# A change to a kernel

A Trainium2 kernel in Tile. Each change is traced through the code before it is run; then its result is given, and at the end why.

## The inputs

From the reference program:

~~~python
D_MODEL = 1024
BATCH = 1
SEQ = 1024
DEPTH = 2
CHUNK = 64
Q_BLOCK = 128
N_MIXERS = 2
N_A_LAYERS = (DEPTH + 1) // 2
N_B_LAYERS = DEPTH // 2
FOX_HEADS = 16
FOX_HEAD_DIM = D_MODEL // FOX_HEADS
GLA_HEADS = 4
GLA_DK = D_MODEL // 2
GLA_DV = D_MODEL
GLA_HK = GLA_DK // GLA_HEADS
GLA_HV = GLA_DV // GLA_HEADS
GLA_RANK = 16
GLA_TAU = 16.0
FFN_HIDDEN = int(math.ceil(8 * D_MODEL / 3 / 256) * 256)
N_MOD = 6
EPS = 1e-6
kernel_name = "fox_gla_adaln_hybrid_trunk"
_drawn_inputs = setup_inputs
def setup_inputs(seed: int = 0) -> dict:
    key = jax.random.key(seed)
    ks = jax.random.split(key, 20)
    f32 = jnp.float32
    def nrm(k, shape, fan_in, mult=1.0):
        return jax.random.normal(k, shape, f32) * (mult * fan_in ** -0.5)
    D = D_MODEL
    fox_cols = 3 * D + FOX_HEADS
    gla_cols = 2 * GLA_DK + 2 * GLA_DV + GLA_RANK
    return {
        "x": jax.random.normal(ks[0], (BATCH, SEQ, D), f32),
        "c": jax.random.normal(ks[1], (BATCH, D), f32),
        "ada_w": nrm(ks[2], (DEPTH, D, N_MOD * D), D, 0.5),
        "ada_b": 0.01 * jax.random.normal(ks[3], (DEPTH, N_MOD * D), f32),
        "norm1_g": 1.0 + 0.02 * jax.random.normal(ks[4], (DEPTH, D), f32),
        "norm2_g": 1.0 + 0.02 * jax.random.normal(ks[5], (DEPTH, D), f32),
        "ffn_w_in": nrm(ks[6], (DEPTH, D, 2 * FFN_HIDDEN), D),
        "ffn_w_out": nrm(ks[7], (DEPTH, FFN_HIDDEN, D), FFN_HIDDEN),
        "fox_w_in": nrm(ks[8], (N_A_LAYERS, D, fox_cols), D),
        "fox_b_f": jax.random.uniform(ks[9], (N_A_LAYERS, FOX_HEADS), f32, 1.0, 4.0),
        "fox_w_out": nrm(ks[10], (N_A_LAYERS, D, D), D),
        "gla_w_in": nrm(ks[11], (N_B_LAYERS, D, gla_cols), D),
        "gla_w_a2": nrm(ks[12], (N_B_LAYERS, GLA_RANK, GLA_DK), GLA_RANK),
        "gla_b_a": 0.1 * jax.random.normal(ks[13], (N_B_LAYERS, GLA_DK), f32),
        "gla_g_o": 1.0 + 0.02 * jax.random.normal(ks[14], (N_B_LAYERS, GLA_DV), f32),
        "gla_w_out": nrm(ks[15], (N_B_LAYERS, GLA_DV, D), GLA_DV),
        "final_g": 1.0 + 0.02 * jax.random.normal(ks[16], (D,), f32),
    }
def setup_inputs(seed=0):
    import zlib
    import numpy as np
    out = dict(_drawn_inputs(seed))
    spreads = {}
    factors = {'ada_b': 3.433,
     'norm1_g': 6.463,
     'norm2_g': 6.647,
     'gla_b_a': 5.56,
     'gla_g_o': 8.0,
     'final_g': 2.865}
    for name, (base, spread) in spreads.items():
        noise = np.random.default_rng([zlib.crc32(name.encode()), seed]).standard_normal(out[name].shape)
        drawn = base * np.exp(spread * noise) if base else spread * noise
        out[name] = __import__('jax').numpy.asarray(drawn.astype(out[name].dtype))
    for name, factor in factors.items():
        out[name] = (out[name] * factor).astype(out[name].dtype)
    return out
~~~

## The kernel

This version passes the check below. Parts that the changes do not touch are left out, as marked.

~~~python
from collections import deque
from contextlib import ExitStack, contextmanager
import concourse.bass as bass
import concourse.tile as tile
from concourse import mybir
from concourse._compat import with_exitstack
from concourse.masks import make_identity
F32 = mybir.dt.float32
FR = mybir.dt.float32r
BF16 = mybir.dt.bfloat16
I32 = mybir.dt.int32
AF = mybir.ActivationFunctionType
ALU = mybir.AluOpType
P = 128
S = 1024
# ... lines 16 to 22 left out
NB = S // (2 * CH)
EPS = 1e-6
NSLOT = 54
class Ring:
# ... lines 27 to 30 left out
    def __call__(self, shape, dtype, name):
        s = self.q.popleft()
        self.q.append(s)
# ... lines 34 to 39 left out
def trunk(ctx, tc, x, c, ada_w, ada_b, norm1_g, norm2_g, ffn_w_in, ffn_w_out,
# ... lines 41 to 46 left out
    big = ctx.enter_context(tc.tile_pool(name="big", bufs=1))
# ... lines 48 to 50 left out
    def ps_rings(*counts):
        r, i = [], 0
        for n in counts:
            r.append(Ring(psp, [f"b{j}" for j in range(i, i + n)]))
# ... lines 55 to 63 left out
    class Views:
        def __init__(self, slots, n, shape, nm, dtype=F32):
            self.v = []
            for s in slots:
                t = big.tile([P, n] + shape, dtype, tag=s, name=f"{nm}_{s}")
# ... lines 69 to 85 left out
    ENG = {"P": mybir.EngineType.PE, "D": mybir.EngineType.DVE, "A": mybir.EngineType.Activation,
           "G": mybir.EngineType.Pool, "S": mybir.EngineType.SP}
    def in_order(n):
        last = {}
        for i in nc.cur_bb.bb.instructions[n:]:
            for e, t in ENG.items():
# ... lines 92 to 96 left out
    def weave(a, ta, b, tb, lags=None):
# ... lines 98 to 101 left out
        while a_on or b_on:
            n = len(bb)
            if a_on and (not b_on or ca * tb <= cb * ta):
# ... lines 105 to 107 left out
                for e, h in hist.items():
                    new = [i for i in bb[n:] if i.engine == ENG[e]]
                    h.append(new[-1] if new else h[-1] if h else None)
            else:
# ... lines 112 to 114 left out
                for e, h in hist.items():
# ... lines 116 to 142 left out
    def enter_ffn():
        sl = list(ws.q)
        opr_["r"], opr_["sg"] = Ring(big, sl[:6]), sl[6:]
# ... lines 146 to 150 left out
        opr_["x"] = Views(list(wr.q), 2, [HALF], "xv").v
    def enter_out():
        sl = list(ws.q)
        opr_["r"], opr_["sg"] = Ring(big, sl[2:]), sl[:2]
        opr_["n"] = [0, 0]
        opr_["x"] = Views(list(wr.q), 2, [HALF], "xv").v
        opr_["a"] = opr_["x"] + Views(sl[:2], 2, [HALF], "wa").v
# ... lines 158 to 166 left out
    def leave_ffn():
        if opr_:
            ws.q = deque(opr_["sg"] + list(opr_["r"].q))
            opr_.clear()
    def load_w(src, name, ws=ws, later=False):
        srcs = src if isinstance(src, tuple) else (src,)
        kk, m = srcs[0].shape[0] // P, sum(s_.shape[1] for s_ in srcs)
        raw = wr([P, kk, m], F32, name)
        c0 = 0
        for s_ in srcs:
            nc.sync.dma_start(raw[:, :, c0:c0 + s_.shape[1]], s_.rearrange("(k p) m -> p k m", p=P))
            c0 += s_.shape[1]
        leave_ffn()
        w = Pair(ws([P, kk, m], FR, name + "h"), ws([P, kk, m], FR, name + "l"))
# ... lines 181 to 200 left out
    def behind_one(e, at):
# ... lines 202 to 204 left out
        for i in bb[n:]:
            if i.engine == ENG[e]:
                tc.add_manual_dep(i, at.name, mybir.DependencyInfo(
                    mybir.DependencyClass.NoSync, mybir.DependencyReason.DATA), reason="order")
    @contextmanager
    def behind_all():
# ... lines 211 to 213 left out
        for i in bb[n:]:
            for e, at in split_after.items():
                if i.engine == ENG[e]:
                    tc.add_manual_dep(i, at.name, mybir.DependencyInfo(
                        mybir.DependencyClass.NoSync, mybir.DependencyReason.DATA), reason="order")
    def load_w16(src, name, ws=ws, later=False):
        raw = wr([P, 8, 16], F32, name)
        nc.sync.dma_start(raw, src.rearrange("(k p) m -> p k m", p=P))
        w = ws([P, 8, P], FR, name)
# ... lines 223 to 236 left out
    class Weights:
# ... lines 238 to 241 left out
        def next(self):
            while self.loads and len(self.got) < self.depth:
                f, *a = self.loads.popleft()
                self.got.append(f(*a))
            return self.got.popleft()
# ... lines 247 to 251 left out
        cs = hsl(hf)
# ... lines 253 to 272 left out
    take = lambda n: [fr.popleft() for _ in range(n)]
# ... lines 274 to 285 left out
    bank = lambda i, shape, nm: psp.tile(shape, F32, tag=f"b{i}", name=nm)
# ... lines 287 to 390 left out
    def ada_steps(l, j, acc, raw_of, nt, ahead):
        steps, got = deque(range(32 // nt)), deque()
        def load():
            if not steps:
                return
            n = steps.popleft()
            raw = raw_of([P, nt * 256], F32, f"ada{l}{j}{n}").rearrange("p (t c) -> p t c", t=nt)
            ada_load(raw, l, j, n, nt)
            got.append(raw)
        for _ in range(ahead):
            load()
        for n in range(32 // nt):
# ... lines 403 to 405 left out
            raw = got.popleft()
# ... lines 407 to 421 left out
    class Pace:
        def __init__(self):
            self.q = deque()
            self.at = 0.0
        def __call__(self, t):
            self.at += t
            while self.q and self.at >= 0:
                w = next(self.q[0], None)
                if w is None:
                    self.q.popleft()
                else:
                    self.at -= w
            if not self.q:
                self.at = 0.0
# ... lines 436 to 439 left out
    def ada1_queue(js, acc, raws_):
        r = Cycle(raws_)
        for j in js:
            ada1.q.append(ada_steps(1, j, acc, r, 2, len(raws_) - 1))
# ... lines 444 to 455 left out
    def new_h(nm):
        return [Pair(big.tile([P, S], FR, tag=H_SL[2 * k], name=f"{nm}h{k}"),
                     big.tile([P, S], FR, tag=H_SL[2 * k + 1], name=f"{nm}l{k}")) for k in range(8)]
# ... lines 459 to 466 left out
        cs = slice(4 * hf, 4 * hf + 4)
# ... lines 468 to 508 left out
    xT_d = tc.dram_tile([8, P, S], F32, name="xT_d")
# ... lines 510 to 528 left out
    def h_rb():
# ... lines 530 to 532 left out
        rbs.append(rb)
    def rb_copy():
        t = big.tile([P, HALF], F32, tag=rb_sl, name="rbs")
        nc.scalar.copy(t, rbs[0])
        rbs.append(t)
# ... lines 538 to 554 left out
    def first_acc(hf):
        return [(w, bank(3 * hf + i, [P, HALF], f"{nm}s{hf}"))
                for i, (nm, w) in enumerate((("f", wf), ("q", wq0), ("k", wk0)))]
# ... lines 558 to 573 left out
    def rms_cols(ss, nm, psr, n=4):
        ss.sums(psr)
        sp = ss.sp
        sp_ins.append(last_ins())
        rs = sm.tile([P, n], F32, tag="rs", name=f"rs{nm}")
        nc.vector.tensor_scalar(rs, sp, 1.0 / D, EPS, op0=ALU.mult, op1=ALU.add)
        nc.gpsimd.tensor_tensor(rs, rs, mhalf[:, 0:n], op=ALU.pow)
        root_ins.update(D=last_of("D"), G=last_of("G"))
        return rs
    def rms_rows(ss, nm, psr):
        return rms_spread(rms_cols(ss, nm, psr), nm, psr)
    def rms_spread(rs, nm, psr):
        rb = psr([P, HALF], F32, f"rb{nm}")
        for t in range(4):
            nc.tensor.matmul(rb[:, psl(t)], rs[:, t:t + 1].to_broadcast([P, P]), ident, start=True, stop=True)
        rb_ins.append(last_ins())
        return rb
    def norm_half(xs, ss, hs, l, hf, psr, tmp, rest=None):
        rb = rms_rows(ss, f"{l}0{hf}", psr)
        gates = [(SPM, sp_ins[-1]), (RBM, last_ins())]
        cs = hsl(hf)
# ... lines 595 to 597 left out
                nc.scalar.activation(hi, y, AF.Identity, bias=mcol(l, 0, k))
                nc.vector.scalar_tensor_tensor(lo, y, mcol(l, 0, k), hi.bitcast(F32),
                                               op0=ALU.add, op1=ALU.subtract)
            else:
                nc.scalar.activation(y, y, AF.Identity, scale=acol(l, 0, k), bias=mcol(l, 0, k))
                nc.scalar.copy(hi, y)
                nc.gpsimd.tensor_sub(lo, y, hi.bitcast(F32))
        for k in range(8):
            y = tmp()
            if k % 2 == 0:
                nc.vector.scalar_tensor_tensor(y, xs[k][:, cs], acol(l, 0, k), rb, op0=ALU.mult, op1=ALU.mult)
            else:
                nc.vector.tensor_mul(y, xs[k][:, cs], rb)
            if rest is not None and k > 4:
                rest.append(lambda k=k, y=y: parts(k, y))
            else:
                parts(k, y)
        return gates
    class SumSq:
        def __init__(self, v, hf, late, one=True):
            w = slice(256 * (hf % 2), 256 * (hf % 2) + 256) if hf > 1 else slice(0, HALF)
            self.v = [v[i][:, w] for i in ((1, 3, 2, 5, 7, 6, 3, 4) if hf else range(8))]
            self.late = late
            self.n, self.done = (2 if hf > 1 else 4), 0
            self.roots = [self.v[0]] + ([] if one else self.v[6:] if hf > 1 else self.v[6:7])
        def sums(self, psr, upto=None):
            if not self.done:
                self.sp = psr([P, self.n], F32, "sp")
            upto = len(self.roots) if upto is None else upto
            for i in range(self.done, upto):
                for t in range(self.n):
                    nc.tensor.matmul(self.sp[:, t:t + 1], self.roots[i][:, psl(t)], ones, start=i == 0 and t == 0,
                                     stop=i == len(self.roots) - 1 and t == self.n - 1)
                if i < len(self.roots) - 1:
                    self.ahead = last_ins()
            self.done = upto
        def __call__(self, m, xk):
            v = self.v
            nc.scalar.activation(v[m], xk, AF.Square)
            if self.late == 0:
                if 0 < m < 9 - len(self.roots):
                    nc.vector.tensor_add(v[0], v[0], v[m])
                return
            if m > 4 and self.late == LATE1:
                if m == 5:
                    nc.vector.tensor_add(v[4], v[4], v[5])
                    nc.vector.tensor_add(v[0], v[0], v[4])
                elif len(self.roots) == 1:
                    nc.vector.tensor_add(v[0], v[0], v[m])
                elif m == 7:
                    nc.vector.tensor_add(v[6], v[6], v[7])
                return
            d = 1
            while m & d:
                (nc.gpsimd if d == 1 and m < 4 else nc.vector).tensor_add(v[m - 2 * d + 1], v[m - 2 * d + 1], v[m - d + 1])
                d *= 2
    class SumFew(SumSq):
        def __init__(self, v, hf):
            w = slice(256 * (hf % 2), 256 * (hf % 2) + 256) if hf > 1 else slice(0, HALF)
            a = [v[i][:, w] for i in ((1, 2, 3, 0) if hf else range(4))]
            self.v = [a[0]] + [a[1 + i % 3] for i in range(7)]
            self.n, self.done = (2 if hf > 1 else 4), 0
            self.roots = [a[0]] + {0: [], 1: [self.v[6]], 2: [], 3: self.v[6:]}[hf]
        def __call__(self, m, xk):
            v = self.v
            nc.scalar.activation(v[m], xk, AF.Square)
            if 0 < m < 8 - (0 if len(self.roots) == 1 else 2):
                nc.vector.tensor_add(v[0], v[0], v[m])
            elif m == 7 and len(self.roots) == 2:
                nc.vector.tensor_add(v[6], v[6], v[7])
    fr = deque(fl)
    vring = Ring(big, take(8))
    qk_free = deque(take(8) + s1_sl)
    qk_all = list(qk_free)
    cumr = Ring(big, take(2))
    lpr = Ring(big, take(3))
    ptr = Ring(big, take(4))
    otr = Ring(big, take(2))
    assert not fr
    sr, tr, orr, pj = ps_rings(2, 3, 1, 2)
# ... lines 678 to 694 stand in the diff
        nc.scalar.mul(QA[0:64, cs], ps[0:64, :], SC)
        nc.scalar.mul(QB[64:128, cs], ps[64:128, :], SC)
        nc.vector.scalar_tensor_tensor(QA[64:128, cs], ps[0:64, :], SC, QA[0:64, cs].bitcast(F32),
                                       op0=ALU.mult, op1=ALU.subtract)
        nc.vector.scalar_tensor_tensor(QB[0:64, cs], ps[64:128, :], SC, QB[64:128, cs].bitcast(F32),
                                       op0=ALU.mult, op1=ALU.subtract)
# ... lines 701 to 708 stand in the diff
        nc.scalar.copy(KB[0:64, cs], ps[64:128, :])
        nc.vector.tensor_sub(KLA[0:64, cs], ps[0:64, :], KA[0:64, cs].bitcast(F32))
        nc.vector.tensor_sub(KLB[64:128, cs], ps[64:128, :], KB[64:128, cs].bitcast(F32))
    def w_loads(wmat, lo, w=P):
        return [(load_w, wmat[:, lo:lo + w], f"w{lo}_")]
    def v_loads(wmat, lo):
        return [(load_w, wmat[psl(k0, 4), lo:lo + 256], f"wv{lo}_{k0}") for k0 in (0, 4)]
    def out_loads(wmat, k0, kc):
        mw = 1024 // kc
        return [(load_w, wmat[psl(k0, kc), m0:m0 + mw], f"wo{k0}_{m0}") for m0 in range(0, D, mw)]
    NPR = NFH // 2
    ODS = (3, 4, 4)
    OD, OC = ODS[0], len(ODS)
    OAT = [sum(ODS[:c_]) for c_ in range(OC)]
    def is_raw(nm_, i):
        return nm_ in ("T3", "T4")
    GROUPS = [(kind, i) for i in range(NPR) for kind in (0, 1)]
    OGROUPS = [(2 + c_, i) for c_ in range(OC) for i in range(4)]
    def op_tile(shape, nm):
        return opr_["r"]([P, 2] + shape, FR, nm)
    def as_pair(t):
        return Pair(t[:, 0], t[:, 1])
    def depth(gr):
        return 4 if gr[0] < 2 else ODS[gr[0] - 2]
    def op_raw(l, gr, abs_, ring=0):
        if not opr_:
            enter_ffn()
        n = depth(gr)
        c0 = (gr[0] * FH if gr[0] < 2 else 0) + gr[1] * 2 * P
        k0 = 0 if gr[0] < 2 else 2 * OAT[gr[0] - 2]
        w = (ffn_w_in if gr[0] < 2 else ffn_w_out)[l]
        for ab in abs_:
            r = raw_view(ring)[:, 0:n * P].rearrange("p (k m) -> p k m", k=n)
            c1 = c0 + ab[0] * P
            if gr[0] < 2:
                src = w[psl(k0 + n * ab[1], n), c1:c1 + P].rearrange("(k p) m -> p k m", p=P)
            else:
                src = w[psl(k0, 2 * n), c1:c1 + P].rearrange("(k h p) m -> h p k m", h=2, p=P)[ab[1]]
            nc.sync.dma_start(r, src)
            raws.setdefault(gr, {})[ab] = r
    def op_block(l, gr, ab, *after):
        t = op_tile([depth(gr), P], f"o{l}{gr[0]}{gr[1]}{ab[0]}{ab[-1]}")
        split(t[:, 0], t[:, 1], raws[gr][ab])
        for a in after:
            op_raw(l, *a)
        return as_pair(t)
    def op_sums(l, gr, *after):
        r = raws[gr]
        a11, a21, a22 = r[A11], r[A21], r[A22]
        n = depth(gr)
        s1 = opr_["s1"][:, 0:n * P].rearrange("p (k m) -> p k m", k=n)
        r["s"] = s1
        nc.gpsimd.tensor_add(s1, a21, a22)
        nc.gpsimd.tensor_sub(a21, a11, a21)
        nc.gpsimd.tensor_sub(a11, s1, a11)
        t = op_tile([n, P], f"o{l}{gr[0]}{gr[1]}s")
        split(t[:, 0], t[:, 1], s1)
        for a in after:
            op_raw(l, *a)
        return as_pair(t)
    def make_s4(gr):
        r = raws[gr]
        nc.gpsimd.tensor_sub(r[A12], r[A12], r[A11])
    def op_s2(l, gr):
        w = op_block(l, gr, A11)
        r = raws[gr]
        nc.gpsimd.tensor_sub(r["s"], r[A11], r[A12])
        return w
    def op_s24(l, gr):
        w = op_block(l, gr, A11)
        make_s4(gr)
        return w
    def op_a12(l, gr):
        w = op_block(l, gr, A12)
        make_s4(gr)
        return w
    def op_first(l, gr, ab, *loads):
        for a in loads:
            op_raw(l, *a)
        return op_block(l, gr, ab)
# ... lines 789 to 793 left out
    def ow_sums(g, ring):
# ... lines 795 to 807 left out
        for nms, r in (((7, 5), raw[1]), ((6, 3), raw[0])):
            d = tc.dram_tile([P, 2, 4, P], F32, name=f"ow{g}{nms[0]}")
            nc.sync.dma_start(d, r)
            ow_d.update({(nm_, g): d[:, j] for j, nm_ in enumerate(nms)})
# ... lines 812 to 832 left out
    def ffn_loads(l):
# ... lines 834 to 840 left out
        for a, n in zip(gs, gs[1:] + [None]):
# ... lines 842 to 874 left out
    zt = lpr([16, S], F32, "zt")
    nbf = cst.tile([16, 1], F32, name="nbf")
    nc.vector.tensor_scalar(nbf, bf, -1.0, None, op0=ALU.mult)
    ze = lpr([16, S], F32, "ze")
    cum = lpr([16, S], F32, "cum")
# ... lines 880 to 883 left out
        cs = hsl(hf)
# ... lines 885 to 893 left out
    def v_split(g, tp, ps):
        v = vring([P, 2, 4, 2, 64], FR, f"v{g}{tp}")
        parts = v.rearrange("p t h a d -> p (t h) a d")
        split(parts[:, :, 0, :], parts[:, :, 1, :], ps.rearrange("p t (h d) -> p (t h) d", h=4))
        vts[g].append(v)
    cums = {}
    def load_cum(h):
        cums[h] = cumr([P, S], F32, f"cum{h}")
# ... lines 902 to 982 left out
    for n, (d, hf) in enumerate(rest0):
# ... lines 984 to 995 left out
        for p_ in steps.get(n, ()):
# ... lines 997 to 1044 left out
    def scores(u):
        p, a, g = u
        t = qkt[p]
        Qs, K1, KL = (t["QA"], t["KA"], t["KLA"]) if a == 0 else (t["QB"], t["KB"], t["KLB"])
# ... lines 1049 to 1055 left out
        for qi in range(2):
# ... lines 1057 to 1059 left out
            for n_, (k0, k1) in enumerate(zip(cuts, cuts[1:])):
# ... lines 1061 to 1077 left out
    def outputs(u, lps):
# ... lines 1079 to 1083 left out
        def trans(b):
# ... lines 1085 to 1093 left out
            pt = ptr([P, 2, 4, P], FR, f"pt{p}{a}{g}{b}")
            split(pt[:, 0, 0:n, :], pt[:, 1, 0:n, :], tp[:, 0:n, :])
            pts.append(pt)
# ... lines 1097 to 1123 left out
    def finish(u, lps):
        p, a, g = u
        if (a, g) == (0, ORDER[0]):
            oTs[p] = otr([P, S], F32, f"oT{p}")
# ... lines 1128 to 1131 left out
        for a in range(2):
            for g in ORDER:
                u = (p, a, g)
                lps = yield from scores(u)
                if p:
                    ada0p(0.8)
                if pending[0] is not None:
                    yield from finish(*pending[0])
                pending[0] = (u, lps)
        if p == 7:
            yield from finish(*pending[0])
    def chain(*gs):
        for g in gs:
            yield from g
    acc0 = acc_r([P, 2, HALF], F32, "acc0")
    ada0p.q.append(ada_pool(0, 5, acc0[:, 0, 256:512], acc0[:, 1]))
    acc0 = acc0[:, 0, 0:256]
    for j in (2, 3, 4):
        ada0.q.append(ada_steps(0, j, acc0, wr, 4, 0))
    run(v_half(0, 0, gates_end))
    q_evac(accs[1][1][1], qkt[0], 1)
    k_evac(accs[1][2][1], qkt[0], 1)
    run(v_half(0, 1, lambda: split_after.update((e, last_of(e)) for e in "ADG")))
    in_order(begin)
    v_last = last_of("D")
    for p in range(7):
        parts = [qk_proj(p + 1, 0), qk_proj(p + 1, 1)]
        if p < 6:
            parts.insert(1, v_half(p // 2 + 1, p % 2))
        weave(attention(p), 23.0, chain(*parts), 31.0 if p < 6 else 20.8, LAGS)
        load_cum(2 * p + 2)
        load_cum(2 * p + 3)
    ada0.flush()
    ada0p.flush()
    def dump(name, tiles):
        if name in dbg:
            for k in range(8):
                nc.sync.dma_start(dbg[name][k], tiles[k])
    def dump_d(name, src):
        if name in dbg:
            for k in range(8):
                t_ = wr([P, S], F32, f"dump{name}{k}")
                nc.sync.dma_start(t_, src[k])
                nc.sync.dma_start(dbg[name][k], t_)
    def reload_h(src_d, hs, k, nm):
        raw = wr([P, S], F32, f"{nm}{k}")
        nc.sync.dma_start(raw, src_d[k])
        split(hs[k].hi, hs[k].lo, raw)
    def out_chunk(k0, kc, hs, xs, l, j, nm, halves, after=None, before=None, mt=2, behind=None):
        for m in range(8):
            if before is not None:
                yield from before(m)
            if m % mt == 0:
                wt = feed.next()
            ms = psl(m % mt)
            for hf in halves:
                cs = hsl(hf)
                ps = pj([P, width(hf)], F32, f"{nm}{k0}{m}{hf}p")
                for k in range(kc):
                    with ExitStack() as es:
                        for m_, ins in behind or ():
                            if m >= m_ and k == 0:
                                es.enter_context(tc.issue_after(ins))
                        mm3(ps, wt.hi[:, k, ms], wt.lo[:, k, ms], hs[k0 + k].hi[:, cs], hs[k0 + k].lo[:, cs],
                            k == 0, k == kc - 1)
                    yield 0.65
                nc.vector.scalar_tensor_tensor(xs[m][:, cs], ps, mcol(l, j, m), xs[m][:, cs],
                                               op0=ALU.mult, op1=ALU.add)
                if after is not None:
                    after(m, hf)
    def last_chunk(k0, kc, hs, xs, l, j, nm, v, norm, mt=2, each=None, meanwhile=None, one=True):
        behind = None
        for hf in (0, 2, 3) if each else (0, 1):
            sq = SumSq(v, hf, (0 if each else LATE1) if hf else 8, one and hf < 3 or not hf)
            def after(m, h_, sq=sq):
                sq(m, xs[m][:, hsl(h_)])
                if each:
                    each(m, h_)
                if meanwhile:
                    meanwhile()
# ... lines 1212 to 1218 stand in the diff
    def fox_tail():
        for k in range(4):
            reload_h(oT_d, oh, k, "or")
        nc.sync.dma_start(xs[0], xT_d[0])
        def ahead(k):
            if 3 <= k < 6:
                reload_h(oT_d, oh, k + 1, "or")
            if k < 7:
                nc.sync.dma_start(xs[k + 1], xT_d[k + 1])
            yield 0.01
        yield from out_chunk(0, 4, oh, xs, 0, 2, "fo", (0, 1), before=ahead)
    weave(attention(7), 27.0, fox_tail(), 36.0, LAGS)
    split(oh[7].hi, oh[7].lo, oTs[7])
    dump_d("oT", oT_d)
    ws.q.extend(list(lpr.q)[:2])
    rest = [s_ for s_ in fl if s_ not in x_slots and s_ not in wr.q and s_ not in ws.q]
    early = [s_ for s_ in rest if s_ in list(vring.q) + qk_all + list(cumr.q)]
    rest = early + [s_ for s_ in rest if s_ not in early] + acc_sl + [s_ for s_ in s1_sl if s_ not in x_slots]
    def ffn_slots(sl):
        assert len(sl) == 19
        ex_sl[:] = sl[16:]
        return {"to": sl[0:4], "b": sl[4:12], "hid": sl[12:16]}
    class Group:
        def __init__(self, kind, i):
            self.kind, self.i = kind, i
    def ffn(l, oh, xs, slots, nm, mid, norm_end, each=None, blocks=None):
        nonlocal pj, pin
        pj, psr = ps_rings(6, 2)
        b = {}
        def block(name, sl):
            b[name] = [big.tile([P, 2, HALF], FR, tag=sl[k], name=f"{name}{l}{k}") for k in range(4)]
        hi = lambda t: t[:, 0]
        lo = lambda t: t[:, 1]
        sv = lambda: Views(slots["to"], 2, [HALF], f"ss{l}").v
        if blocks:
            ss0, sv = blocks[0](sv)
        else:
            sv = sv()
        block("B11", slots["b"][0:4])
        block("B21", slots["b"][4:8])
        yav = Views(slots["hid"], 2, [HALF], f"ya{l}")
        ya = [yav() for _ in range(8)]
        ss1 = []
        sh = lambda k: mcol(l, 3, k)
        ds = sm.tile([P, 4], F32, tag="ds", name=f"ds{l}")
        nc.vector.tensor_sub(ds, modc[:, l, 3, 4:8], modc[:, l, 3, 0:4])
        def normed(y, k, hf, rb):
            nc.vector.scalar_tensor_tensor(y, xs[k][:, hsl(hf)], acol(l, 1, k), rb, op0=ALU.mult, op1=ALU.mult)
        def split_t(t, y, shift=None):
            if shift is None:
                nc.scalar.copy(hi(t), y)
                nc.vector.tensor_sub(lo(t), y, hi(t).bitcast(F32))
            else:
                nc.scalar.activation(hi(t), y, AF.Identity, bias=shift)
                nc.vector.scalar_tensor_tensor(lo(t), y, shift, hi(t).bitcast(F32), op0=ALU.add, op1=ALU.subtract)
        def norm(hf, ss):
            if hf == 1:
                ss1.append(ss)
                return
            rb = rms_rows(ss, f"{l}10", psr)
            gates = [(SPM, sp_ins[-1]), (RBM, last_ins())]
            for k in range(8):
                normed(ya[k], k, 0, rb)
                split_t((b["B11"] + b["B21"])[k], ya[k], sh(k))
            return gates
        if blocks:
            norm(1, blocks[1](sv, norm(0, ss0)))
            pj.q.rotate(2)
        else:
            last_chunk(4, 4, oh, xs, l, 2, nm, sv, norm, one=False)
        dump(f"xa{l}", xs)
        sg = opr_["sg"]
        x_sp = tc.dram_tile([8, P, S], F32, name=f"x_sp{l}")
        for k in range(8):
            nc.sync.dma_start(x_sp[k], xs[k])
        sgt = {}
        def gate_view(i, key):
            if i % 2:
                return xs[key[0]][:, hsl(key[1])]
            if key[0] not in sgt:
                sgt[key[0]] = Views(sg[key[0]:key[0] + 1], 2, [HALF], f"sg{l}{key[0]}").v
            return sgt[key[0]][key[1]]
        hb = Cycle([xs[k].bitcast(FR).rearrange("p (a b) -> p a b", a=2) for k in range(2, 6)])
# ... lines 1302 to 1316 left out
        def tick():
            n_late[0] += 1
            while late and late[0][0] <= n_late[0]:
                late.popleft()[1]()
        def defer(n, f):
            late.append((max(n_late[0] + n, late[-1][0] if late else 0), f))
# ... lines 1323 to 1325 left out
        def hid_done(i, key):
            end = i >= OAT[-1]
            v = {nm_: gate_view(i, k_) for k_, nm_ in BN[end].items()}
# ... lines 1329 to 1331 left out
            got[i] = got.get(i, 0) + 1
# ... lines 1333 to 1372 left out
        pin = Ring(psp, list(pj.q))
        gs = [Group(*g) for g in GROUPS]
        wgs = [[[None, None], [None, None]] for _ in range(2)]
        def plain_tile(kind, m, hf, after=(), steps=()):
            wg = wgs[kind]
            ps = pin([P, HALF], F32, f"p{l}")
            for k in range(8):
# ... lines 1380 to 1388 left out
                if k in dict(steps):
                    at = last_ins()
                    with tc.issue_after(at):
# ... lines 1392 to 1399 left out
        def spread():
            r1.append(rms_spread(r1[0], f"{l}11", psr))
        r1 = []
        plain_tile(0, 0, 0)
        plain_tile(0, 1, 0, (), ((KS[0], lambda: ss1[0].sums(psr, 1)),
                                 (KS[1], lambda: r1.append(rms_cols(ss1[0], f"{l}11", psr))),
# ... lines 1406 to 1414 left out
        def second_half(rb):
            y = y12 + y22
            lows = []
            for k in range(8 + 6):
# ... lines 1419 to 1422 left out
                if 0 <= k < 8:
                    split_t((B12 + B22)[k], y[k], sh(k))
                    lows.append(last_of("D"))
# ... lines 1426 to 1431 left out
        pin.q.extend(psr.q)
# ... lines 1433 to 1445 left out
        bk = list(pin.q)
# ... lines 1447 to 1451 left out
        late_raw = Cycle(list(tmpv) + [opr_["u"][0]])
# ... lines 1453 to 1459 left out
        assert len(sg) == 2 and len(tsl) == 30 and all(len(a) == 7 * n for a, n in zip(SL, ODS))
        def part(c_):
# ... lines 1462 to 1464 left out
            order = list(range(7 * n_k)) if c_ else list(FIRST)
# ... lines 1466 to 1468 left out
            at = lambda n: (nms[n // n_k], n % n_k)
            def fetch(dst, src):
                with tc.issue_after(pre[0]) if pre else ExitStack():
                    nc.sync.dma_start(dst, src)
                if c_ == OC - 1:
                    pre[:] = [last_of("S")]
            def load_raw(n):
                nm_, k = at(n)
# ... lines 1477 to 1480 left out
            for j, n in enumerate(order):
                nm_, k = at(n)
                t = tiles[nm_][k] = big.tile([P, 2, HALF], FR, tag=SL[c_][n], name=f"{nm_}o{l}{c_}{k}")
# ... lines 1484 to 1526 left out
        bk = list(pin.q) + list(pj.q)
# ... lines 1528 to 1530 left out
            zs[i] = big.tile([P, 2, HALF], F32, tag=slots["to"][i], name=f"z{l}{i}")
        UPTO = ([0, 12, 15, 18, 21, 24, 27], [4, 7, 11, 13, 14, 14, 16])
        for c_ in range(OC - 1):
# ... lines 1534 to 1536 left out
            for i in range(4):
# ... lines 1538 to 1540 left out
                def p_(j):
                    ps = prod(feed.next(), o[c_][ONAMES[j]])
                    if i < 3:
                        at = 7 * i + j + 1
                        advance(at * 9 // 21 if not last else sum(at >= a for a in (6, 11, 14, 20)))
                    else:
                        advance(UPTO[c_][j])
                    if last and j == (2 if i < 3 else 4):
                        if i == 3:
                            sv.extend(Views(sb[0:2], 2, [HALF], f"se{l}").v)
# ... lines 1551 to 1579 left out
                if i == 3:
                    ends.extend(gates_)
# ... lines 1582 to 1607 left out
        def meanwhile(g, n):
# ... lines 1609 to 1612 left out
            if ends:
                ends.popleft()()
# ... lines 1615 to 1654 left out
    def norm_mixer(hf, ss, tmp):
        if not hs1:
            hs1.extend(new_h("h1"))
# ... lines 1658 to 1660 left out
        if hf:
            marks.update(root_ins)
            norm_end.append(last_of("A"))
# ... lines 1664 to 1666 left out
    def mid(*js):
        v = Views(slots["hid"], 2, [HALF], f"ad{js[0]}").v
        ada1_queue(js, v[0][:, 0:256], v[1:4])
        ada1.at -= 20.0
# ... lines 1671 to 1674 left out
    split_after.update(marks)
    dump("xb0", xs)
    x_d = tc.dram_tile([8, P, S], F32, name="x_d")
# ... lines 1678 to 1700 left out
    og_d = tc.dram_tile([8, P, S], F32, name="og_d")
# ... lines 1702 to 1704 left out
    S_t = big.tile([P, 2, 2, 256], FR, tag=s_slot, name="S_t")
# ... lines 1706 to 1710 left out
    w2t = big.tile([P, 512], FR, tag=wslot, name="w2t")
    aT = big.tile([P, S], FR, tag=aslot, name="aT")
# ... lines 1713 to 1720 left out
        cs = hsl(hf)
# ... lines 1722 to 1725 left out
    def gv_first(t, wv, after=()):
        if t % 2 == 0:
            vt.append(vr([P, 2, 2, 256], FR, f"gvt0{t}"))
# ... lines 1729 to 1739 left out
    def gv_body(h, wv, tp, sums):
# ... lines 1741 to 1745 left out
        v = vr([P, 2, 2, 256], FR, f"gvt{h}{tp}")
        split(v[:, 0], v[:, 1], ps)
        return v
    def gate_tiles(h):
        return Tr([P, S], F32, f"b16_{h}"), Tr([P, S], F32, f"t2_{h}")
# ... lines 1751 to 1762 left out
    def gate_body(h, bt=None):
# ... lines 1764 to 1776 left out
        ei = Tr([P, S], F32, f"ei{h}")
# ... lines 1778 to 1781 left out
    def head_front(h, b16, t2, ei, nmid, sums):
        wk = feed.next()
        kin = Pair(kir([P, S], FR, f"kih{h}"), kir([P, S], FR, f"kil{h}"))
# ... lines 1785 to 1799 left out
        qt = [Pair(qr([P, S], FR, f"gq{h}{i}h"), qr([P, S], FR, f"gq{h}{i}l")) for i in range(2)]
        for hf in range(2):
# ... lines 1802 to 1805 left out
            for t, f in zip(qt, (ei, b16)):
# ... lines 1807 to 1812 left out
    def head_back(h, kin, qt, t2, dec, vt, gs, need):
        qb, qs = qt
        kd = Pair(kdr([P, 8, P], FR, f"kdh{h}"), kdr([P, 8, P], FR, f"kdl{h}"))
# ... lines 1816 to 1820 left out
        def intra(g):
            ap = atr([P, 4, P], F32, f"at{h}{g}")
# ... lines 1823 to 1828 left out
            ahl = athl([P, 2, 4, P], FR, f"ahl{h}{g}")
            split(ahl[:, 0], ahl[:, 1], az)
            return ahl
        st = {"S": None, "sp": None}
        def state(n):
# ... lines 1834 to 1839 left out
            else:
                nc.vector.scalar_tensor_tensor(Sn, st["S"], dec[:, n:n + 1], kv, op0=ALU.mult, op1=ALU.add)
            st["S"] = Sn
# ... lines 1843 to 1858 left out
        for g in range(2):
# ... lines 1860 to 1865 left out
            for half in range(2):
# ... lines 1867 to 1887 left out
                on_last.update((e, last_of(e)) for e in "AD")
# ... lines 1889 to 1905 left out
    split_after.update(marks)
    gvr = Ring(psp, list(pj.q) + list(opr.q))
# ... lines 1908 to 1914 left out
    split_after.update((e, last_of(e)) for e in "AD")
# ... lines 1916 to 1918 left out
    split_after.update(marks)
    with tc.issue_after(rb_ins[-1]):
        gs = [gsr([P, S], F32, f"gs0{i}") for i in range(2)]
# ... lines 1922 to 1951 left out
    T_SL.update({(nm_, j): H_SL[o_ + j] for nm_, o_ in (("T4", 0), ("T1", 4), ("B21", 12)) for j in range(4)})
    T_SL.update({("B11", j): H_SL[(j + 2) % 4] for j in range(4)})
# ... lines 1954 to 1958 left out
    def ob_split(nm_, j, y):
        t = ob[nm_][j] = big.tile([P, 2, HALF], FR, tag=T_SL[(nm_, j)], name=f"go{nm_}{j}")
        split(t[:, 0], t[:, 1], y)
    def og_load(k, sl):
        og_t[k] = big.tile([P, S], F32, tag=sl, name=f"og{k}_{sl}")
# ... lines 1964 to 1984 left out
    for h in range(4):
# ... lines 1986 to 1988 left out
        if h:
            gs = [gsr([P, S], F32, f"gs{h}{i}") for i in range(2)]
# ... lines 1991 to 2010 left out
    def load_x1(k):
        xs[k] = big.tile([P, S], F32, tag=x_slots[k], name=f"x1_{k}")
# ... lines 2013 to 2021 left out
    def out_blocks(views):
        og_t.update({k: gtile[k] for k in (6, 7)})
# ... lines 2024 to 2037 left out
        split_after.update(on_last)
# ... lines 2039 to 2096 left out
        ends_.extend(pa)
        return sq, sv
    ends_ = []
    def out_ends(sv, behind):
        sq = SumSq(sv, 1, LATE1, False)
        for n in range(8):
            g = n % 4
            ps = ends_[g] if n > 3 else bank(4 + g % 2, [P, HALF], f"od{g}")
            with ExitStack() as es:
                for n_, ins in zip(OUT_N, (i for _, i in behind)):
# ... lines 2107 to 2119 left out
    def final_norm(hf, ss, tmp):
        n = width(hf) // P
        rs = rms_cols(ss, f"f{hf}", pin, n)
        ring = Ring(psp, list(pin.q) + list(pj.q)) if hf == 3 else pin
# ... lines 2124 to 2149 left out
def kernel(**inputs):
# ... lines 2151 to 2157 left out
    for name in _INS:
        a = _np.ascontiguousarray(inputs[name])
        arrays[f"in_{name}_dram"] = a
        args.append(nc.dram_tensor(f"in_{name}_dram", a.shape, _mybir.dt.from_np(a.dtype), kind="ExternalInput").ap())
    for i, (shape, dtype) in enumerate(_OUTS):
        dt = _mybir.dt.from_np(_np.dtype(dtype))
        args.append(nc.dram_tensor(f"out_{i}_dram", shape, dt, kind="ExternalOutput").ap())
# ... lines 2165 to 2169 left out
~~~

## The check

Each version is built for the chip and then run in the instruction-level simulator with its race detector on. The run must end, and the outputs must be finite and agree with the reference within bounds. A version can fail by a data race, a semaphore race, a deadlock, NaN or inf, wrong values, a read of memory that it has not written, or a refusal by the build. The simulator fills memory that was never written with NaN and refuses most reads of bytes that still belong to an earlier tile. Tile gives a tile its slot at its first write; tiles of one tag take their slots in the order in which the code first writes them, while other ready work may be reordered; a deadlock over slots is found when the kernel is built. The race detector takes semaphore waits and drains, with what follows from them, as order. Queue order serves between TensorE's matmuls and transposes, except in the row-tile case below; on another engine it does not order a compute instruction's write after an earlier compute instruction's read, whatever the distance. It also counts as data races, when nothing orders them, two engines on one PSUM bank and 32-partition quadrant, reads included; two matmuls from different row tiles of one tiling mode into one bank and quadrant; and two Pool instructions in which different Q7 cores both read or both write the same 16 partitions, the cores being counted from each operand's start partition. A wait on an engine's compute instruction covers its earlier compute instructions. Most reads of SBUF or PSUM bytes last written under another tensor's name are refused, padding included.

## Change 1, to the kernel above

~~~diff
--- before.py
+++ after.py
@@ -678,17 +678,22 @@
     cum_d = tc.dram_tile([16, S], F32, name="cum_d")
     oT_d = tc.dram_tile([8, P, S], F32, name="oT_d")
     SC = -(64 ** -0.5)
-    qk_at = {}
+    qk_at, kl, kl_sl = {}, {}, []
     def qk_tiles(p):
-        at = {nm: qk_free.popleft() for nm in ("QA", "QB", "KA")}
+        at = {nm: qk_free.popleft() for nm in ("QA", "QB")}
         if p:
             before = qk_at.pop(p - 1)
-            at.update(zip(("KB", "KLA", "KLB"), (before[nm] for nm in ("QA", "KA", "KLA"))))
-            qk_free.extend(before[nm] for nm in ("QB", "KB", "KLB"))
+            at.update(KA=before["QA"], KB=before["KA"])
+            qk_free.extend(before[nm] for nm in ("QB", "KB"))
         else:
-            at.update({nm: qk_free.popleft() for nm in ("KB", "KLA", "KLB")})
+            at.update({nm: qk_free.popleft() for nm in ("KA", "KB")})
+        new = {0: ("KLA", "KLB"), 1: ("KLC",)}.get(p, ())
+        for nm in new:
+            kl_sl.append(qk_free.popleft())
+            kl[nm] = big.tile([P, S], FR, tag=kl_sl[-1], name=nm)
         qk_at[p] = at
-        return {nm: big.tile([P, S], FR, tag=sl, name=f"{nm}{p}") for nm, sl in at.items()}
+        t = {nm: big.tile([P, S], FR, tag=sl, name=f"{nm}{p}") for nm, sl in at.items()}
+        return t | {"KLA": kl["KLA"], "KLB": kl["KLC" if p % 2 else "KLB"], "zero": [(kl[nm], nm != "KLA") for nm in new]}
     def q_evac(ps, t, hf):
         cs = hsl(hf)
         QA, QB = t["QA"], t["QB"]
@@ -701,8 +706,6 @@
     def k_evac(ps, t, hf):
         cs = hsl(hf)
         KA, KB, KLA, KLB = t["KA"], t["KB"], t["KLA"], t["KLB"]
-        nc.gpsimd.memset(KLA[64:128, cs].bitcast(F32), 0.0)
-        nc.gpsimd.memset(KLB[0:64, cs].bitcast(F32), 0.0)
         nc.scalar.copy(KA[0:64, cs], ps[0:64, :])
         nc.scalar.copy(KB[64:128, cs], ps[64:128, :])
         nc.scalar.copy(KA[64:128, cs], ps[0:64, :])
@@ -1212,7 +1215,7 @@
             run(out_chunk(k0, kc, hs, xs, l, j, f"{nm}{hf}", (hf,), after,
                           mt=mt, behind=behind))
             behind = norm(hf, sq)
-    idle = [s_ for s_ in list(vring.q)[:4] + list(qk_free)[:3]]
+    idle = [s_ for s_ in list(vring.q)[:4] + list(qk_free)[:2] + kl_sl[1:2]]
     oh = new_h("oh")
     x_slots = idle + [list(otr.q)[-1]]
     xs = [big.tile([P, S], F32, tag=x_slots[k], name=f"x0_{k}") for k in range(8)]
~~~

### Trace

1. The diff, hunk by hunk.
- Hunk 1a: `qk_tiles(p)` pops two slots (`QA`, `QB`) instead of three. For p > 0, `KA` takes the slot of the previous `QA`, `KB` that of the previous `KA`, and the previous `QB` and `KB` slots return to `qk_free`.
- Hunk 1b: `KLA`, `KLB` (made at p = 0) and `KLC` (made at p = 1) become lasting tiles of pool `big`, shape `[P, S]`, `FR`, with slots recorded in `kl_sl`. The returned dict maps `"KLB"` to `KLC` on odd p and adds a key `"zero"`.
- Hunk 2: `k_evac` loses two GpSimd memsets, of `KLA[64:128, cs]` and `KLB[0:64, cs]`.
- Hunk 3: `idle` takes two slots of `qk_free` plus `kl_sl[1:2]` instead of three slots of `qk_free`.
- No PSUM bank, shape or pool size changes.

2. Slot count. `qk_free = deque(take(8) + s1_sl)`; the length of `s1_sl` is left out. The old code pops 6 at p = 0 and 3 at p = 1 before it frees any, so the length is at least 9. With slots s0 to s8 the new code runs as follows.
- p = 0: QA s0, QB s1, KA s2, KB s3, KLA s4, KLB s5; free [s6, s7, s8].
- p = 1: QA s6, QB s7, KA s0, KB s2; s1 and s3 return; KLC pops s8; free [s1, s3].
- p = 2: QA s1, QB s3, KA s6, KB s0; free [s7, s2].
- p = 3: QA s7, QB s2, KA s1, KB s6; free [s3, s0].
- p = 4: QA s3, QB s0, KA s7, KB s1. p = 5: QA s2, QB s6, KA s3, KB s7. p = 6: QA s0, QB s1, KA s2, KB s3.
- p = 7: QA s6, QB s7, KA s0, KB s2; free [s1, s3].
No `popleft` meets an empty deque, and the total of slots is unchanged.

3. Can a slot wait form a cycle? `KA` of p + 1 sits on the slot of `QA` of p, and `KB` of p + 1 on that of `KA` of p. Both old tiles are read only by head a = 0: `(t["QA"], t["KA"], t["KLA"]) if a == 0`. The old code reused `QA`, `KA` and `KLA` of p for `KB`, `KLA` and `KLB` of p + 1, all first written in `k_evac`. So `k_evac` of p + 1 waits on the same event as before: the end of the a = 0 scores of p. `QA` and `QB` of p + 1 take slots freed from p − 1, whose attention is finished. Where `k_evac` falls inside the `weave` is left out. For `k_evac` as a whole the printed lines add no new event to wait for; `KA` of p + 1 alone now waits for the slot of `QA` of p, where it took a free slot before.

4. Reuse of the lasting tiles across heads. `KLA` is one tile for all p. `nc.vector.tensor_sub(KLA[0:64, cs], ps[0:64, :], ...)` of p + 1 overwrites bytes that `scores((p, 0, g))` reads. Tile orders the write after the reads traced before it. A read traced after it would see the keys of p + 1. In the old code `KLA` of p gave its slot to `KLB` of p + 1, a different tile, so its passing does not show this order; that the a = 0 reads of p precede that `k_evac` rests on the `weave`, whose order is partly left out. For a = 1, `attention(p)` is still reading its `"KLB"` while `k_evac` of p + 1 writes. The alternation closes this: p = 0 reads KLB while p = 1 writes KLC, p = 1 reads KLC while p = 2 writes KLB, p = 6 reads KLB while p = 7 writes KLC.

5. Hunk 3. After p = 7, `list(qk_free)[:2]` is [s1, s3], last held by `QB` and `KB` of p = 6. `kl_sl` is [s4, s5, s8], so `kl_sl[1:2]` is s5, tile `KLB`, last read at p = 6. p = 7 is odd and uses `KLC` on s8. `idle` has 4 + 2 + 1 = 7 entries, and `x_slots = idle + [list(otr.q)[-1]]` has 8, matching `range(8)`. `xs[6]` lands on s5 and is first written by `nc.sync.dma_start(xs[k + 1], xT_d[k + 1])` at k = 5 in `fox_tail`. One reader may trail: the `pending` unit (6, 1, last g) is finished in `attention(7)`, but `finish` takes `lps`, and the printed use of `KL` is in `scores`. Slots s4 and s8 stay in `qk_all`, so those of them in `fl` reach `rest` and `early` as before. This hunk holds.

6. Hunk 2: who writes each byte of the low-part tiles? After the change the printed writers are `tensor_sub(KLA[0:64, cs], ...)` and `tensor_sub(KLB[64:128, cs], ...)`. Partitions 64 to 127 of `KLA` and 0 to 63 of `KLB` and `KLC` had one writer each, the two deleted memsets. The new entry `"zero": [(kl[nm], nm != "KLA") for nm in new]` lists the tiles and a flag for the half, but it only builds a list and emits no instruction. The diff adds no line that takes `t["zero"]`. The key is new, and the old dict held only the six tile names, so the code outside the diff was written without it. Those halves, 64 partitions by 4096 bytes in each of three tiles, are never written under the names `KLA`, `KLB`, `KLC`.

7. Are those halves read? The matmul lines of `scores` (1049 to 1077) are left out. The printed writers fix the layout. `QA[0:64]` holds the high part of q and `QA[64:128]` the low part. `KA[0:64]` and `KA[64:128]` both hold `ps[0:64, :]`, so a 128-deep product of `QA` and `KA` gives q_hi·k_hi + q_lo·k_hi. The third term q_hi·k_lo comes from `QA` against `KLA`, with k_lo on 0:64 opposite q_hi and zeros on 64:128 opposite q_lo. `KLB` mirrors this: data on 64:128 opposite the high part in `QB[64:128]`, zeros on 0:64. `scores` binds `KL` to the whole tile for both heads. The zeros sit exactly where a full 128-partition operand needs them and have no other printed purpose. This points to a read of all 128 partitions of `KL`.

8. What the first such read meets. It comes in `scores((0, 0, ORDER[0]))`, on `KLA[64:128]` in s4. s4 comes from `take(8)` out of `fr = deque(fl)`, a slot list that an earlier `take` (line 273) already drew from. If an earlier tile wrote s4, its bytes were last written under another name and the read is refused. If none did, they are unwritten memory, which the check also lists as a failure. The same holds for `KLB[0:64]` at a = 1 and for `KLC[0:64]` at p = 1, on s8, possibly a slot of `s1_sl` used earlier.

9. Waits that go with the memsets. They were the first writes of `KLA` and `KLB`, so they carried the slot wait, and the score matmuls waited on them. The first write is now the Vector `tensor_sub`, and Tile places the slot wait there. A GpSimd to TensorE edge disappears with the data it guarded. No other access loses its order, and no instruction is added to any engine.

10. Weighing. Slots, alternation and `x_slots` close in steps 2 to 5, so a refused build, a deadlock or a race is unlikely. One fault stands on every schedule: half of each low-part key tile has lost its only writer, and the layout says the score matmul reads it. It is met at the first head, before any output is stored. The forecast is a refused read of bytes not written under the tile's name. A pass would need `scores` to slice `KL` to 64 partitions, which the old memsets speak against.

Verdict before the run: it reads memory that it has not written, or goes out of bounds (chance of passing: 4 in 100).

### Result

The version read memory that it had not written, or went out of bounds.

~~~text
RuntimeError: Attempt to read data for sbuf tensor KLA_203 (id: 71) accessed memory that's potentially conflicting with
  - adas30_s39_13_322 (line 35, id: 85)
~~~

## Trying a fix

Steps 6 to 8 found this fault. The message refuses a read of KLA_203 (id: 71) over bytes still belonging to adas30_s39_13_322 (id: 85, its line 35), likely in KLA[64:128], whose memset went. k_evac must consume "zero", covering KLB and KLC too.

~~~diff
--- before.py
+++ after.py
@@ -707,4 +707,7 @@
         cs = hsl(hf)
         KA, KB, KLA, KLB = t["KA"], t["KB"], t["KLA"], t["KLB"]
+        for z, low in t["zero"]:
+            rows = slice(0, 64) if low else slice(64, 128)
+            nc.gpsimd.memset(z[rows, cs].bitcast(F32), 0.0)
         nc.scalar.copy(KA[0:64, cs], ps[0:64, :])
         nc.scalar.copy(KB[64:128, cs], ps[64:128, :])
~~~

Each lasting tile gets zeros in both column halves at its first k_evac, where the old memsets stood: KLA and KLB at p = 0, KLC at p = 1. Later evacuations write only the other 64 partitions, so the zeros stay. No slot is added. The remaining risk is one the first fault could hide: KLA of p + 1 overwriting keys that a = 0 scores traced later still need, inside the left-out weave order. Chance of passing: 87 in 100.

The patched version passed the check.

The refused read of `KLA`, gone once the memsets are back, bears out the missing zeros there; no run tested `KLB` or `KLC` without theirs. The doubt over `KLA` and the `weave` order closes in the simulator; the patched version was not run on a chip. The patch cures the fault and gives up nothing of the change: three tiles are zeroed once per column half. That each first `k_evac` covers both column halves rests partly on left-out calls. The `idle` hunk was not tested alone.

## Why change 1 failed

The deciding rule is the check's: most reads of bytes last written under another tensor's name are refused, and this read was. Before the change, `nc.gpsimd.memset(KLA[64:128, cs].bitcast(F32), 0.0)` protected this read, and its twin did so for `KLB[0:64, cs]`. The reader is likely a score matmul in the left-out lines of `scores`.

A chip would likely be harmed too (not run, and the matmul lines are left out). By the layout in `q_evac`, the stale values on `KLA[64:128]` would multiply the low part of q in `QA[64:128]` and add a false term to the scores. Its size depends on those bytes.

The trace in hindsight. Step 6 decided it: `"zero"` "only builds a list and emits no instruction". The slot walk in step 2 recounts for nine slots, a length assumed because `s1_sl` is left out. Step 7 inferred the 128-partition read from the layout and the deleted memsets, since the matmul lines are left out. The refused read of `KLA` and the pass once the other half is zeroed bear it out. Step 8's doubt is settled for `KLA`: the bytes belonged to another tile, and the read was refused. Steps 3 and 4 rested on left-out `weave` and `qk_proj` lines. The patched version keeps the same slot, alternation and `idle` code, so those doubts close in the simulator. No second fault showed.

To carry over. When a change moves the zero-fill of a tile's padding half from every use to one time, find the instruction that now does it. A new list or flag that no line consumes leaves those partitions with the slot's earlier bytes or with memory never written, which matters as soon as an instruction reads them.
